# A change to a kernel

A Trainium2 kernel in raw Bass. Each change is traced through the code before it is run; then its result is given, and at the end why.

## The inputs

From the reference program:

~~~python
D_MODEL = 1024
BATCH = 1
SEQ = 512
DEPTH = 1
MLA_HEADS = 8
MLA_NOPE = 64
MLA_ROPE = 32
MLA_V = 64
MLA_Q_LORA = 512
MLA_KV_LORA = 256
DIL_HEADS = 8
DIL_HEAD_DIM = 64
DIL_PATTERNS = ((128, 1), (512, 4), (2048, 16))
DIL_WIDTH = DIL_HEADS * DIL_HEAD_DIM
MIX_WIDTH = MLA_HEADS * MLA_V + DIL_WIDTH
IN_COLS = MLA_Q_LORA + MLA_KV_LORA + MLA_ROPE + 3 * DIL_WIDTH
SPLITS = (MLA_Q_LORA,
          MLA_Q_LORA + MLA_KV_LORA,
          MLA_Q_LORA + MLA_KV_LORA + MLA_ROPE,
          MLA_Q_LORA + MLA_KV_LORA + MLA_ROPE + DIL_WIDTH,
          MLA_Q_LORA + MLA_KV_LORA + MLA_ROPE + 2 * DIL_WIDTH)
D_FF = 2816
CONV_WIDTH = 3
ROPE_THETA = 10000.0
EPS = 1e-6
Q_BLOCK = 128
NEG_INF = -1e30
DEPTH_2 = 2
MIX_WIDTH_2 = D_MODEL
DA_WIDTH = MIX_WIDTH_2 // 2
SC_WIDTH = MIX_WIDTH_2 // 4
LRU_WIDTH = MIX_WIDTH_2 - DA_WIDTH - SC_WIDTH
DA_HEAD_DIM = 64
DA_HEADS = DA_WIDTH // (2 * DA_HEAD_DIM)
NUM_BUCKETS = 32
MAX_DISTANCE = 128
SUBLN_EPS = 1e-5
SC_KERNEL = 3
def setup_inputs(seed=0):
    out = dict(first_inputs(seed))
    for name, value in second_inputs(seed + 1).items():
        if name != "x":
            out[name + "_2"] = value
    return out
def setup_inputs(seed=0):
    import zlib
    import numpy as np
    out = dict(_drawn_inputs(seed))
    spreads = {}
    factors = {'g_mix_norm': 5.883,
     'g_q_lat': 8.0,
     'g_kv_lat': 3.434,
     'g_mla_q_nope': 8.0,
     'g_mla_q_pe': 8.0,
     'g_mla_k_nope': 8.0,
     'g_mla_k_pe': 8.0,
     'g_dil_q': 8.0,
     'g_dil_k': 8.0,
     'b_conv': 4.054,
     'ffn1_norm_2': 4.244,
     'lam_k1_2': 5.199,
     'lam_k2_2': 8.0,
     'subln_gain_2': 20.081,
     'lru_conv_b_2': 113.392,
     'lru_ba_2': 200.0,
     'lru_bx_2': 200.0,
     'ffn2_norm_2': 6.284,
     'final_norm_2': 20.871,
     'lru_wa_2': 28.008,
     'lru_lambda_2': 25.312,
     'lru_conv_w_2': 8.0,
     'lru_wx_2': 8.0}
    for name, (base, spread) in spreads.items():
        noise = np.random.default_rng([zlib.crc32(name.encode()), seed]).standard_normal(out[name].shape)
        drawn = base * np.exp(spread * noise) if base else spread * noise
        out[name] = __import__('jax').numpy.asarray(drawn.astype(out[name].dtype))
    for name, factor in factors.items():
        out[name] = (out[name] * factor).astype(out[name].dtype)
    return out
~~~

## The kernel

This version passes the check below. Parts that the changes do not touch are left out, as marked.

~~~python
from contextlib import ExitStack
import math
import numpy as np
import concourse.bass as bass
from concourse import mybir
from concourse.alu_op_type import AluOpType as ALU
ACT = mybir.ActivationFunctionType
F32 = mybir.dt.float32
F32R = mybir.dt.float32r
I32 = mybir.dt.int32
P = 128
S = 512
D = 1024
DT = D // P
FF = 2816
FT = FF // P
HALF = FT // 2
UB = 16
# ... lines 19 to 21 left out
U_ADA, U_IN1, U_QB, U_KVB, U_O = 24, 10, 2, 1, 4
# ... lines 23 to 45 left out
COL, NCOL = column_plan()
# ... lines 47 to 57 left out
        self.per, self.marks, self.used, self.late = {}, {}, set(), ()
class Program:
# ... lines 60 to 86 left out
    def resolve_at(self, name, top, engine):
        for depth in range(top, -1, -1):
            if name in self.scopes[depth]:
                return self.scopes[depth][name]
            if depth:
                L = self.loops[depth - 1]
# ... lines 93 to 104 left out
    def wait(self, engine, *waits, apart=True):
        if self.dry:
            for w in waits:
                if not isinstance(w, Token):
                    self.resolve(w, engine)
            return
        e, latest = self.eng[engine], {}
        self.sem("spare_" + engine)
        for w in waits:
            for t in ([w] if isinstance(w, Token) else self.resolve(w, engine)):
                v = self.value(t)
                key = (t.sem, not isinstance(v, int), tuple(id(L) for L in t.loops if L.open))
                first = self.value(t) if isinstance(v, int) else self.first_turn(t)
                if key not in latest or latest[key][0] < first:
                    latest[key] = (first, v)
        by_register, waited = False, set()
        for (sem, register, _), (first, v) in sorted(latest.items(), key=lambda kv: kv[0][1]):
            if register:
                if sem in waited:
                    e.sem_inc(self.sem("spare_" + engine), 1)
                waited.add(sem)
                assert first > 0, (engine, sem, first)
                by_register = True
            elif v <= self.known.get((engine, sem), 0):
                continue
            else:
                self.known[engine, sem] = v
            e.wait_ge(self.sem(sem), v)
        if by_register and apart:
            e.sem_inc(self.sem("spare_" + engine), 1)
    def run(self, engine, make, *waits, sem=None, by=1, mark=None, apart=False):
        name = sem or engine
        self.sem(name)
        self.wait(engine, *waits, apart=apart or engine == "pool")
# ... lines 139 to 145 left out
    def mark(self, name, *tokens):
        self.scopes[-1][name] = list(tokens)
    def pe(self, make, *waits, **kw):
        return self.run("pe", make, *waits, **kw)
    def act(self, make, *waits, **kw):
        return self.run("act", make, *waits, **kw)
    def dve(self, make, *waits, **kw):
        return self.run("dve", make, *waits, **kw)
    def pool(self, make, *waits, **kw):
        return self.run("pool", make, *waits, **kw)
# ... lines 156 to 158 left out
    def loop(self, n, body, late=()):
        L, start, dry = Loop(n), dict(self.count), self.dry
        for real in ((False,) if dry else (False, True)):
            self.loops.append(L)
            self.scopes.append({})
            if not real:
                self.dry, L.i = True, 0
                body(0)
                self.dry = dry
                L.per = {k: v - start.get(k, 0) for k, v in self.count.items() if v != start.get(k, 0)}
                L.marks = dict(self.scopes[-1])
                for k in self.count:
                    self.count[k] = start.get(k, 0)
            else:
                self.loops.pop()
                scope = self.scopes.pop()
                L.i = 0
                left = sorted((e, n) for e, n in L.used if n in L.marks and not self.covered(L, n, e))
                L.late = tuple(u for u in late if u in left)
                for engine in sorted({e for e, _ in left}):
                    self.wait(engine, *(n for e, n in left if e == engine and (e, n) not in L.late))
                self.loops.append(L)
                self.scopes.append(scope)
                with self.nc.Fori(0, n) as i:
                    L.i = i
                    body(i)
            scope = self.scopes.pop()
            self.loops.pop()
            if not real and not dry:
                continue
        L.open = False
        for k, v in L.per.items():
            self.count[k] = start.get(k, 0) + n * v
        self.scopes[-1].update(scope)
def build(nc, wstream, x_in, pos_in, cols_in, layer_in, const_in, strip_in, bucket_in, rel_in, lru_in, y_out):
    scratch = nc.dram_tensor("bias_by_distance", (8, 640), F32, kind="Internal").ap()
    strips_dram = nc.dram_tensor("bias_strips", (8, P, S), F32, kind="Internal").ap()
    with ExitStack() as ctx:
# ... lines 197 to 208 left out
        ahi = place("ahi", [P, DT, S], F32R)
        alo = place("alo", [P, DT, S], F32R)
        big = top[0]
        hhi = place("hhi", [P, FT, S], F32R)
        hlo = place("hlo", [P, FT, S], F32R)
        def region(name, tile, shape, dt=F32):
            return place(name, shape, dt, at=big + int(tile * TILE))
# ... lines 216 to 222 left out
        sq = [place(f"sq{s}", [P, S]) for s in range(2)]
        tmp = [place(f"tmp{s}", [P, S]) for s in range(4)]
        rstd = place("rstd", [P, S])
        ps = ctx.enter_context(nc.psum_tensor("ps", [P, 8, S], F32))
        def C(name, w=P):
            return const[:, CONST[name]:CONST[name] + w]
        def col(name, j=0):
            return cols[:, COL[name] + j:COL[name] + j + 1]
# ... lines 231 to 234 left out
        EPS, SUB_EPS, HALF_PI = (small[:, n:n + 1] for n in range(3))
# ... lines 236 to 241 left out
        for e in ("act", "dve", "pe", "sp", "pool"):
            k.wait(e, Token("start", 1, ()), t_small)
# ... lines 244 to 249 left out
        k.sem("hi"), k.sem("use")
# ... lines 251 to 265 left out
        def split():
# ... lines 267 to 270 left out
            k.act(lambda e: e.activation(whi[s][:], raw[r][:], ACT.Copy), loaded,
                  *([count("use", g - 1)] if g >= 2 else []), sem="hi")
            k.dve(lambda e: e.tensor_tensor(wlo[s][:], raw[r][:], whi[s][:].bitcast(F32), ALU.subtract),
                  count("hi", g + 1), sem=f"free{r}")
# ... lines 275 to 279 left out
        def product(blocks, first=(), inputs=None, last_part=True):
            u = k.count["use"]
            s = u % 2
            v = u + ahead[s]
            if k.dry and inputs:
                k.wait("pe", *(inputs.values() if isinstance(inputs, dict) else inputs))
            def make(e):
                ins, seen = None, {blocks[0][-1]}
                for b, out, m, rhi, rlo, start, stop, n in blocks:
                    if inputs and n not in seen:
                        seen.add(n)
                        k.wait("pe", inputs[n])
                    ins = mm3(e, out, s, b, m, rhi, rlo, start, stop)
                return ins
            if inputs:
                first = [*first, inputs[blocks[0][-1]]]
            if last_part:
                k.pe(make, count(f"free{v % 2}", v // 2 + 1), *first, sem="use")
                split()
                return count("use", u + 1)
            return k.pe(make, count(f"free{v % 2}", v // 2 + 1), *first)
        def bank(b, m=P, n=S, lo=0):
            return ps[lo:lo + m, b, 0:n]
        def hilo(dst_hi, dst_lo, src, *waits, shift=None, mark=None):
            if shift is None:
                t1 = k.act(lambda e: e.activation(dst_hi(), src, ACT.Copy), *waits)
                t2 = k.dve(lambda e: e.tensor_tensor(dst_lo(), src, dst_hi().bitcast(F32), ALU.subtract), t1)
            else:
                t1 = k.act(lambda e: e.activation(dst_hi(), src, ACT.Identity, bias=shift), *waits)
                t2 = k.dve(lambda e: e.scalar_tensor_tensor(dst_lo(), src, shift, dst_hi().bitcast(F32),
# ... lines 310 to 313 left out
        def norm(src, n, width, gain, shift=None, dst=0, out=None, ready=(), clear=()):
            for j in range(n):
                t = k.act(lambda e: e.activation(sq[j % 2][:], src(j), ACT.Square), f"sq{j % 2}", *ready)
                k.pe(lambda e: e.matmul(bank(7), C("ones"), sq[j % 2][:], start=(j == 0), stop=(j == n - 1)),
                     t, "bank7", t_const, mark=f"sq{j % 2}")
            t = k.act(lambda e: e.activation(rstd[:], bank(7), ACT.Sqrt, bias=EPS, scale=1.0 / width),
                      f"sq{(n - 1) % 2}", "rstd", mark="bank7")
            t_r = k.dve(lambda e: e.reciprocal(rstd[:], rstd[:]), t)
            tokens = []
            for j in range(n):
                if out is not None:
                    t = k.dve(lambda e: e.scalar_tensor_tensor(out(j), src(j), gain(j), rstd[:], ALU.mult, ALU.mult),
                              t_r, *clear)
                    tokens.append(t)
                    continue
                b = j % 2
                t = k.dve(lambda e: e.scalar_tensor_tensor(tmp[b][:], src(j), gain(j), rstd[:], ALU.mult, ALU.mult),
                          t_r, f"tmp{b}")
                tokens.append(hilo(lambda: ahi[:, dst + j, :], lambda: alo[:, dst + j, :], tmp[b][:], t, *clear,
                                   shift=shift(j) if shift else None, mark=f"tmp{b}"))
            k.mark("rstd", t)
            return tokens
        def unit_of(banks, tokens=None, parts=None):
            parts = parts or (lambda kt: (ahi[:, kt, :], alo[:, kt, :]))
            return product([(kt * 2 + m, bank(banks[m]), P, *parts(kt), kt == 0, kt == DT - 1, kt)
                            for kt in range(DT) for m in range(2)], [f"bank{b}" for b in banks], tokens)
# ... lines 340 to 343 left out
        def wide(tokens, n_units, evac, after_first=None, parts=None):
            def chunk(c, j, tokens=None):
                banks = (2 * (c % 2), 2 * (c % 2) + 1)
                t = unit_of(banks, tokens, parts=parts)
                if tokens and c == 0 and after_first:
                    after_first()
                evac(j, banks, t)
                k.mark(f"a{c}", last("dve"))
            for c in range(2):
                chunk(c, 2 * c, tokens)
            if n_units == 4:
                for c in range(2):
                    chunk(c, 4 + 2 * c)
            elif n_units >= 6:
                k.loop(n_units // 2 - 1, lambda i: [chunk(c, i * 4 + (4 + 2 * c)) for c in range(2)])
            if n_units % 2:
                chunk(0, 2 * n_units - 2)
        def into(dst):
            def evac(j, banks, t):
                k.act(lambda e: e.activation(one(dst, j), bank(banks[0]), ACT.Copy), t, mark=f"bank{banks[0]}")
                k.dve(lambda e: e.tensor_copy(one(dst, j + 1), bank(banks[1])), t, mark=f"bank{banks[1]}")
            return evac
        def into_scaled(dst):
            def evac(j, banks, t):
                for m in range(2):
                    k.dve(lambda e: e.tensor_tensor(one(dst, j + m), bank(banks[m]), rstd[:], ALU.mult), t, "rstd",
                          mark=f"bank{banks[m]}")
            return evac
        def one(dst, j, rows=P, lo=0):
            if isinstance(j, int):
                return dst[lo:lo + rows, j, :]
            return dst[lo:lo + rows, bass.ds(j, 1), :].rearrange("p a n -> p (a n)")
        def clear_sum():
            k.dve(lambda e: e.memset(rstd[:], 0.0), "rstd", last("dve"), mark="sum")
        def residual(scale, gain=None):
            def evac(j, banks, t):
                for m in range(2):
                    tx = k.dve(lambda e: e.scalar_tensor_tensor(one(x, j + m), bank(banks[m]), scale(j + m), one(x, j + m),
                                                                ALU.mult, ALU.add), t, mark=f"bank{banks[m]}")
                    if gain:
                        split_input(j + m, gain, tx)
                    tq = k.act(lambda e: e.activation(sq[m][:], one(x, j + m), ACT.Square), tx, f"sq{m}", apart=True)
                    ts = k.dve(lambda e: e.tensor_tensor(rstd[:], rstd[:], sq[m][:], ALU.add), tq, "sum", mark="sum")
                    k.mark(f"sq{m}", ts)
            return evac
        def split_input(j, gain, t):
            t = k.act(lambda e: e.activation(one(ahi, j), one(x, j), ACT.Copy, scale=gain(j)), t, "ahi_read",
                      apart=True)
# ... lines 392 to 397 left out
        def down(scale, gain):
            clear_sum()
            def body(i):
                for c in range(2):
                    banks = (2 * c, 2 * c + 1)
# ... lines 403 to 408 left out
                    evac = residual(scale, gain)
# ... lines 410 to 414 left out
        def last(engine):
            return Token(engine, k.count[engine], tuple(k.loops))
        def used():
            return count("use", k.count["use"])
        def plain_pair(i, tokens=None, after_first=None):
# ... lines 420 to 423 left out
            for m in range(2):
                t = k.dve(lambda e: e.tensor_tensor(tmp[m][:], bank(m), rstd[:], ALU.mult), tg, f"tmp{m}", "rstd", mark=f"bank{m}")
                ts.append(k.act(lambda e: e.activation(tmp[m][:], tmp[m][:], ACT.Silu), t))
                ts[m] = k.pool(lambda e: e.tensor_tensor(tmp[m][:], tmp[m][:], rstd[:], ALU.mult), ts[m])
            tv = unit_of((2, 3), tokens)
            for m in range(2):
                t = k.dve(lambda e: e.tensor_tensor(tmp[m][:], tmp[m][:], bank(2 + m), ALU.mult), tv, ts[m],
                          mark=f"bank{2 + m}")
                hilo(lambda: one(hhi, i * 2 + m), lambda: one(hlo, i * 2 + m), tmp[m][:], t, mark=f"tmp{m}")
        def conv_pair(i, tokens=None, after_first=None):
            def conv(b, dst, off, t, name):
                j = i * 2 + off
                t = k.act(lambda e: e.activation(dst[:], bank(b), ACT.Identity, bias=dyn(cols, j + COL["b_conv"]),
                                                 scale=dyn(cols, j + COL["w_conv2"])), t, name)
                for d, w in ((1, "w_conv1"), (2, "w_conv0")):
                    t = k.dve(lambda e: e.scalar_tensor_tensor(dst[:, d:], bank(b, n=S - d), dyn(cols, j + COL[w]), dst[:, d:],
                                                               ALU.mult, ALU.add), t)
                k.mark(f"bank{b}", t)
                return t
            tg = unit_of((0, 1), tokens)
            ts = []
            for m in range(2):
                t = conv(m, tmp[m], m, tg, f"tmp{m}")
                ts.append(k.act(lambda e: e.activation(tmp[m][:], tmp[m][:], ACT.Silu), t))
            tv = unit_of((2, 3), tokens)
            for m in range(2):
                t = conv(2 + m, tmp[2 + m], FT + m, tv, f"tmp{2 + m}")
                t = k.dve(lambda e: e.tensor_tensor(tmp[m][:], tmp[m][:], tmp[2 + m][:], ALU.mult), t, ts[m],
                          mark=f"tmp{2 + m}")
                hilo(lambda: one(hhi, i * 2 + m), lambda: one(hlo, i * 2 + m), tmp[m][:], t, mark=f"tmp{m}")
        def feed_forward(pair_of, tokens, scale, gain, after_first=None):
            pair_of(0, tokens, after_first)
            k.loop(HALF - 1, lambda i: pair_of(i + 1))
            k.mark("hidden", last("act"), last("dve"))
            k.mark("ahi_read", used())
# ... lines 459 to 486 stand in the diff
        def scores_steps(q, key, d, lo, strip, scale, E, stat, slot, ready, t_strip=()):
            done = {}
            for i in (3, 2, 0, 1):
                b, off, _ = QAT[i]
                done[i] = k.pe(lambda e: e.matmul(ps[:, b, off:off + P * (i + 1)], q[lo:lo + d, P * i:P * (i + 1)],
                                                  key[lo:lo + d, 0:P * (i + 1)], start=True, stop=True),
                               *ready, f"bank{b}")
            done[2] = done[0]
            for i in (3, 2, 0, 1):
                b, off, at = QAT[i]
                tm = k.dve(lambda e: e.tensor_tensor_reduce(
                    out=E[:, at:at + P * (i + 1)], in0=ps[:, b, off:off + P * (i + 1)],
                    in1=strip[:, S - P * (i + 1):S], scale=scale, scalar=-3e38, op0=ALU.add, op1=ALU.max,
                    accum_out=stat[:, i:i + 1]), done[i], f"E{slot}", *t_strip, mark=f"bank{b}", apart=True)
            t = k.dve(lambda e: e.tensor_scalar(stat[:, 4:8], stat[:, 0:4], -1.0, None, ALU.mult), tm)
            yield
            for i in (3, 2, 0, 1):
                at = QAT[i][2]
                te = k.act(lambda e: e.activation(E[:, at:at + P * (i + 1)], E[:, at:at + P * (i + 1)], ACT.Exp,
                                                  bias=stat[:, 4 + i:5 + i], accum_out=stat[:, 8 + i:9 + i]), t)
            yield k.dve(lambda e: e.reciprocal(stat[:, 12:16], stat[:, 8:12]), te)
        def scores(*args):
            return list(scores_steps(*args))[-1]
        def mix_values(E, t_e, PT, vtok, dv, lo, t_v):
            tp = []
            for b, w, at in ((0, 512, 0), (1, 512, 512), (2, 256, 1024)):
                tb = (3, 4, 3)[b]
                def make(e):
                    for j in range(4):
                        if KAT[j][0] == b:
                            for i in range(j, 4):
                                src = QAT[i][2] + P * j
# ... lines 519 to 534 left out
        def weave(*plans):
            turn, live = 0, list(plans)
            while live:
                for plan in list(live):
                    if plan[0] <= turn and next(plan[1], "end") == "end":
                        live.remove(plan)
                turn += 1
        z1 = region("z1", 0, [P, 19, S])
        qt = region("qt", 19, [P, 8, S])
        kvt = region("kvt", 27, [P, 8, S])
        tables = [region(f"table{n}", 35 + n, [P, S]) for n in range(4)]
# ... lines 546 to 572 left out
        for h in range(8):
            b = 4 + h % 2
            t1 = k.pe(lambda e: e.matmul(bank(b), flip[:], hankel[:, h, :], start=True, stop=True), t, t_flip, f"flip{h % 2}")
# ... lines 576 to 584 left out
        for n, f in enumerate(("freq_dil", "freq_mla")):
            a, m, r, q = (angle[:, j, :] for j in range(4))
            cos, sin = tables[2 * n], tables[2 * n + 1]
# ... lines 588 to 593 left out
            t1 = k.act(lambda e: e.activation(sin[:], a, ACT.Sin), t)
            t = k.act(lambda e: e.activation(r, a, ACT.Abs), t)
            t = k.act(lambda e: e.activation(cos[:], r, ACT.Sin, bias=HALF_PI, scale=-1.0), t, mark="angle")
        t_tab = t
# ... lines 598 to 600 left out
        def ada(j, bank_of):
            rows, turned = bank_of
            for m in range(2):
                r, loaded, v = take()
                if not k.dry:
                    L = k.loops[-1] if k.loops else None
                    ada_at.extend((j if isinstance(j, int) else n, v + n * (L.per["take"] if L else 0), m)
                                  for n in range(L.n if L else 1))
                def make(e):
                    for kt in range(DT):
                        ins = e.matmul(ps[0:1, rows[m], 0:2 * P], small[:, 8 + kt:9 + kt], raw[r][:, 2 * kt:2 * kt + 2, :],
                                       start=(kt == 0), stop=(kt == DT - 1))
                    return ins
                t = k.pe(make, loaded, t_c, f"bank{rows[m]}", sem=f"free{r}")
                t = count(f"free{r}", k.count[f"free{r}"])
                k.dve(lambda e: e.tensor_copy(ada_row[:, m, :], ps[0:1, rows[m], 0:2 * P]), t, "ada_row", mark=f"bank{rows[m]}")
            def make(e):
                for n in range(4):
                    ins = e.matmul(ps[:, turned, n:n + 1], ada_row[0:1, n // 2, P * (n % 2):P * (n % 2) + P], ONE,
                                   start=True, stop=True)
                return ins
            t = k.pe(make, last("dve"), f"bank{turned}", mark="ada_row")
            k.dve(lambda e: e.tensor_tensor(dyn(mod, j * 4, 4), ps[:, turned, 0:4], dyn(cols, j * 4 + COL["b_ada"], 4), ALU.add),
                  t, mark=f"bank{turned}")
        k.loop(ADA_EARLY // 2, lambda i: ada(i, ((0, 1), 2)))
        t_mod = last("dve")
        def scaled_gain(n, g, c):
            t = k.dve(lambda e: e.tensor_scalar(gcol[:, 8 * n:8 * n + 8], mod[:, c:c + 8], 1.0, None, ALU.add), last("dve"))
            return k.dve(lambda e: e.tensor_tensor(gcol[:, 8 * n:8 * n + 8], gcol[:, 8 * n:8 * n + 8],
                                                   cols[:, COL[g]:COL[g] + 8], ALU.mult), t)
        t_g = scaled_gain(0, "g_mix", 8)
        for _ in range(2):
            split()
        tokens = norm(lambda j: x[:, j, :], DT, D, lambda j: gcol[:, j:j + 1], lambda j: mod[:, j:j + 1],
# ... lines 635 to 679 stand in the diff
        vtok = region("vtok", 5, [P, 4, P])
        qs = [region("qs0", 37.5, [P, S]), region("qs1", 38.5, [P, S])]
        ks = [region("ks0", 42, [P, S]), region("ks1", 43, [P, S])]
        stat = [place(f"stat{s}", [P, 16]) for s in range(2)]
        for e in ("act", "dve", "pool", "pe"):
            k.wait(e, *t_prep)
        for s in range(2):
            t_kpe = k.dve(lambda e: e.tensor_copy(ks[s][64:96, :], z1[64:96, 18, :]))
        def attend_heads(heads, strip, scale, i, dst, j_ada):
            st = []
            for s, (q, key, d, lo, t_qk, V, olo) in enumerate(heads):
                t = scores(q, key, d, lo, strip, scale, E[s], stat[s], s, t_qk, (t_strip, t_strip2))
                k.mark(f"QK{s}", last("pe"))
                for b in (3, 2, 0, 1):
                    at = QAT[b][2]
                    t2 = k.dve(lambda e: e.tensor_scalar(E[s][:, at:at + P * (b + 1)], E[s][:, at:at + P * (b + 1)],
                                                         stat[s][:, 12 + b:13 + b], None, ALU.mult), t)
                st.append(t2)
            for s, (q, key, d, lo, t_qk, V, olo) in enumerate(heads):
# ... lines 699 to 703 left out
                hilo(lambda: one(ahi, dst(i), 64, olo), lambda: one(alo, dst(i), 64, olo), o, t_o, mark="bank5")
            ada(i + j_ada, ((6, 7), 6))
        def mla(i):
            heads = []
            for s in range(2):
                t1 = k.pool(lambda e: e.tensor_copy(qs[s][0:96, :], one(qt, i * 2 + s, 96)), f"QK{s}")
                t2 = k.pool(lambda e: e.tensor_copy(ks[s][0:64, :], one(kvt, i * 2 + s, 64)))
                t3 = k.pool(lambda e: e.tensor_copy(sq[s][:], one(kvt, i * 2 + s)), f"V{s}")
# ... lines 712 to 724 left out
        def dil(i):
            t1 = k.pool(lambda e: e.tensor_copy(qs[0][:], one(z1, i + 6)), "QK0", "QK1")
            t2 = k.pool(lambda e: e.tensor_copy(ks[0][:], one(z1, i + 10)))
# ... lines 728 to 738 left out
            heads = [(qs[0], ks[0], 64, 64 * s, (t2,), values, 64 * s) for s in range(2)]
# ... lines 740 to 743 left out
        for e in ("pe", "act", "dve"):
            k.wait(e, last("dve"), last("act"), last("pe"))
# ... lines 746 to 749 left out
        tokens = []
# ... lines 751 to 760 left out
        for _ in range(U_PAD):
# ... lines 762 to 767 left out
        W = [region(f"W{n}", 39.5 + n, [P, S]) for n in range(4)] + [tmp[3]]
        stat4 = [stat, [place(f"stat{s}", [P, 16]) for s in range(2, 4)]]
        bd = place("bd", [P, 4, P])
        def head(h):
# ... lines 772 to 794 left out
            for i in (3, 2, 0, 1):
                at, w = QAT[i][2], P * (i + 1)
                t1 = k.dve(lambda e: e.tensor_scalar(E1[:, at:at + w], E1[:, at:at + w], stat1[:, 12 + i:13 + i],
                                                     None, ALU.mult), t)
            for i in (3, 2, 0, 1):
                at, w = QAT[i][2], P * (i + 1)
                t2 = k.dve(lambda e: e.scalar_tensor_tensor(E0[:, at:at + w], E0[:, at:at + w], stat0[:, 12 + i:13 + i],
# ... lines 802 to 817 left out
        def shifted(dst, src, taps, *waits, bias=None):
            if bias is not None:
                t = k.act(lambda e: e.activation(dst, src, ACT.Identity, bias=bias, scale=taps[0]), *waits)
            else:
                t = k.act(lambda e: e.activation(dst, src, ACT.Copy, scale=taps[0]), *waits)
# ... lines 823 to 826 left out
        def decay():
# ... lines 828 to 832 left out
            t1 = k.act(lambda e: e.activation(sc[2], sc[1], ACT.Ln), t)
# ... lines 834 to 843 left out
        def recurrence(f, t_sp, t_x, t_bd):
            nsp = small[:, 24 + f:25 + f]
            xr, r, g, a, th = (w[:] for w in W)
            t_xr = shifted(xr, z2[:, 12 + f, :], [lcol("lru_w", 2 * n + f) for n in (3, 2, 1, 0)], t_x, "W",
                           bias=lcol("lru_b", f))
# ... lines 849 to 854 left out
            t_a = k.act(lambda e: e.activation(a, r, ACT.Exp, scale=nsp), t_r, t_sp)
            t_t = k.act(lambda e: e.activation(th, r, ACT.Tanh, scale=nsp), t_r)
            t1 = k.pool(lambda e: e.tensor_tensor(g, g, xr, ALU.mult), t_i)
# ... lines 858 to 873 left out
        def gated(f, t_x):
            t = k.act(lambda e: e.activation(tmp[2][:], z2[:, 20 + f, :], ACT.Gelu_apprx_tanh), t_x, "tmp2")
            mixed[6 + f] = k.dve(lambda e: e.tensor_tensor(z2[:, 12 + f, :], tmp[2][:], z2[:, 12 + f, :], ALU.mult), t, rec[f],
                                 mark="tmp2")
        mixed, rec = {}, {}
        MIXED_AT = (0, 1, 2, 3, 14, 15, 12, 13)
        def mixed_parts(n):
            hi, lo = (4 + n, 8 + n) if n < 4 else (2 * n + 8, 2 * n + 9) if n < 6 else (n + 14, n + 16)
            return tuple(hhi[:, t, :] if t < FT else hlo[:, t - FT, :] for t in (hi, lo))
        def split_mixed(n):
            src = z2[:, MIXED_AT[n], :]
            hi, lo = mixed_parts(n)
            mixed[n] = hilo(lambda: hi, lambda: lo, src, mixed[n], *([mixed[4], mixed[5]] if n < 6 else [mixed[6], mixed[7], "E00"]))
        def layer(l):
            t_lc = k.dma("pool", "d_lc", lc[:], lambda: layer_in[bass.ds(l, 1)].rearrange("a p n -> (a p) n"),
                         last("act"), last("dve"), last("pe"))
            t_bd = k.dma("pool", "d_bd", bd[:], lambda: lru_in[bass.ds(l, 1)].rearrange("a p b n -> (a p) b n"))
            k.mark("lc", t_lc)
            feed_forward(plain_pair, down_inputs(), lambda j: 0.5, lambda j: dyn(lc, j + LCOL["mix"]), root)
            for n in range(2):
                t = k.dve(lambda e: e.tensor_tensor(small[0:64, 16 + n:17 + n], lc[0:64, LCOL["lam"] + 2 * n:LCOL["lam"] + 2 * n + 1],
                                                    lc[0:64, LCOL["lam"] + 2 * n + 1:LCOL["lam"] + 2 * n + 2], ALU.mult), t_lc)
            t_l = t
            wide(down_inputs(), 6, into_scaled(z2), root)
            t_q = last("dve")
            t = k.pe(lambda e: e.matmul(ps[:, 5, 0:2], C("ones")[0:64, :], small[0:64, 16:18], start=True, stop=True), t_l, "bank5")
            t = k.act(lambda e: e.activation(small[:, 18:20], ps[:, 5, 0:2], ACT.Exp), t, mark="bank5")
            t = k.dve(lambda e: e.tensor_tensor(small[:, 20:21], small[:, 18:19], small[:, 19:20], ALU.subtract), t)
            t = k.dve(lambda e: e.tensor_tensor(small[:, 20:21], small[:, 20:21], lcol("lam_init"), ALU.add), t)
            t = k.dve(lambda e: e.tensor_scalar(small[:, 21:22], small[:, 20:21], -1.0, None, ALU.mult), t)
# ... lines 904 to 911 stand in the diff
                    for m in range(2):
                        quarter_of(2 * m, (6, 7))
                        yield
                        t = quarter_of(2 * m + 1, (6, 7))
                        ready[2 * u + m] = k.dve(lambda e: e.tensor_tensor(z2[:, 2 * u + m, :], bank(6 + m), rstd[:], ALU.mult),
                                                 t, mark=f"bank{6 + m}")
                        yield
                skip()
                k.mark("ahi_read", used())
            def mixers():
                for f in range(2):
                    yield from recurrence(f, t_sp, ready[12 + f], t_bd)
                    yield
                yield
                for f in range(2):
                    yield from short_conv(f, ready[18 + f])
            def finish():
                for f in range(2):
                    gated(f, ready[20 + f])
# ... lines 931 to 937 stand in the diff
            feed_forward(plain_pair, down_inputs(), lambda j: 0.5, lambda j: dyn(lc, j + LCOL["next"]), root)
        k.loop(LAYERS, layer)
        root()
        for j in range(DT):
            k.dve(lambda e: e.scalar_tensor_tensor(x[:, j, :], x[:, j, :], col("final", j), rstd[:], ALU.mult, ALU.mult),
                  "rstd", last("act"))
        k.dma("sp", "d_out", y_out, x[:], last("dve"))
        nc.sync.wait_ge(k.sem("d_out"), 16)
        for s in range(2):
            nc.sync.wait_ge(k.sem(f"ld{s}"), 16 * (U_ALL // 2))
    return sorted(v for _, v, _ in ada_at)
def blocks_of(w, order):
    out = np.zeros((len(order), P, P), w.dtype)
    for n, b in enumerate(order):
        if b is not None:
            kt, c, width = b
            out[n, :, :width] = w[kt * P:(kt + 1) * P, c:c + width]
    return out
def wide_order(n, first=0):
    return [(kt, first + 256 * u + P * m, P) for u in range(n) for kt in range(DT) for m in range(2)]
def down_order():
    order = []
    for pair in range(4):
        for part in range(3):
            blocks = [(8 * part + kt, 256 * pair + P * m, P) for kt in range(min(8, FT - 8 * part)) for m in range(2)]
            order += blocks + [None] * (UB - len(blocks))
    return order
# ... lines 965 to 977 stand in the diff
            order = [(kt, 256 * j + P * m, P) for kt in range(DT) for m in range(2)]
            parts.append(blocks_of(a, order))
            parts.append(blocks_of(b, [(kt, c + off, w) for kt, c, w in order]))
    pairs(v["w_up"][0], v["w_up"][0], FF)
    parts.append(blocks_of(v["w_down"][0], down_order()))
    parts.append(np.zeros((U_PAD * UB, P, P), np.float32))
    tiles = list(range(12)) + [18, 19] + list(range(12, 18)) + [20, 21]
    in2 = [(kt, P * tiles[2 * u + m], P) for u in range(11) for kt in range(DT) for m in range(2)]
    for l in range(LAYERS):
        for n in (1, 2):
            if n == 2:
                parts.append(blocks_of(v["w_in_2"][l], in2 + [None] * UB))
                parts.append(blocks_of(v["w_out_2"][l], wide_order(4)))
            pairs(v[f"ffn{n}_gate_2"][l], v[f"ffn{n}_up_2"][l], 0)
            parts.append(blocks_of(v[f"ffn{n}_down_2"][l], down_order()))
    parts.append(np.zeros((2 * UB, P, P), np.float32))
    rest = np.concatenate(parts).reshape(-1, UB, P, P)
    ada = blocks_of(v["w_ada"][0], wide_order(U_ADA)).reshape(-1, UB, P, P)
    s = np.empty((U_ALL, UB, P, P), np.float32)
    s[ada_at] = ada
    s[np.setdiff1d(np.arange(U_ALL), ada_at)] = rest
# ... lines 999 to 1008 left out
def constants():
    ident = np.eye(P)
    ones = np.ones((P, P))
    blk64 = np.kron(np.eye(2), np.ones((64, 64)) / 64)
    blkq = np.zeros((P, P))
# ... lines 1014 to 1034 left out
    table = np.zeros((P, 1280 + P), np.float32)
# ... lines 1036 to 1039 left out
def kernel(**inputs):
# ... lines 1041 to 1043 left out
    const, strips, table = constants()
# ... lines 1045 to 1047 left out
    cols = columns_of(COL, NCOL, {
# ... lines 1049 to 1051 left out
        "g_dq": np.tile(v["g_dil_q"][0], 2), "g_dk": np.tile(v["g_dil_k"][0], 2), "g_ffn": v["g_ffn_norm"],
# ... lines 1053 to 1086 left out
    args = [nc.dram_tensor(name, shapes[name], mybir.dt.from_np(a.dtype), kind="ExternalInput").ap() for name, a in arrays.items()]
    args.append(nc.dram_tensor("y_out", (P, DT, S), F32, kind="ExternalOutput").ap())
# ... lines 1089 to 1092 left out
~~~

## The check

Each version is built for the chip and then run in the instruction-level simulator with its race detector on. The run must end, and the outputs must be finite and agree with the reference within bounds. A version can fail by a data race, a semaphore race, a deadlock, NaN or inf, wrong values, a read of memory that it has not written, or a refusal by the build. The simulator fills memory that was never written with NaN and refuses most reads of bytes that still belong to an earlier tile.

## Change 1, to the kernel above

~~~diff
--- before.py
+++ after.py
@@ -459,28 +459,28 @@
             for e in ("act", "dve"):
                 k.wait(e, "lc")
             down(scale, gain)
-        def head_norm(src, dst, rows, ones_name, gain, t_in, b, s, tables=None):
-            t = k.act(lambda e: e.activation(sq[s][0:rows, :], src(), ACT.Square), f"sq{s}", *t_in)
-            t = k.pe(lambda e: e.matmul(bank(b, rows), C(ones_name)[0:rows, 0:rows], sq[s][0:rows, :], start=True, stop=True),
-                     t, f"bank{b}", mark=f"sq{s}", apart=True)
-            t = k.act(lambda e: e.activation(sq[s][0:rows, :], bank(b, rows), ACT.Sqrt, bias=EPS[0:rows]), t)
-            t = k.dve(lambda e: e.reciprocal(sq[s][0:rows, :], sq[s][0:rows, :]), t)
-            y = tmp[s]
-            if tables is None:
-                t = k.dve(lambda e: e.scalar_tensor_tensor(dst(), src(), gain[0:rows], sq[s][0:rows, :], ALU.mult, ALU.mult), t)
-                k.mark(f"sq{s}", t)
-                k.mark(f"bank{b}", t)
-                return t
-            cos, sin, perm = tables
-            ty = k.dve(lambda e: e.scalar_tensor_tensor(y[0:rows, :], src(), gain[0:rows], sq[s][0:rows, :], ALU.mult, ALU.mult),
-                       t, f"tmp{s}")
-            t = k.pe(lambda e: e.matmul(bank(b, rows), C(perm)[0:rows, 0:rows], y[0:rows, :], start=True, stop=True), ty)
-            t2 = k.dve(lambda e: e.tensor_tensor(sq[s][0:rows, :], bank(b, rows), sin[0:rows, :], ALU.mult), t)
-            t1 = k.pool(lambda e: e.tensor_tensor(y[0:rows, :], y[0:rows, :], cos[0:rows, :], ALU.mult), t)
-            t = k.dve(lambda e: e.tensor_tensor(dst(), y[0:rows, :], sq[s][0:rows, :], ALU.add), t1, t2)
-            for name in (f"sq{s}", f"bank{b}", f"tmp{s}"):
+        def head_norm(tile, rows, ones_name, gain, t_in, s, table):
+            r, y = (w[0:rows, :] for w in slots[s])
+            t = k.act(lambda e: e.activation(r, tile, ACT.Square), f"sq{s}", t_in)
+            yield
+            t = k.pe(lambda e: e.matmul(bank(s, rows), C(ones_name)[0:rows, 0:rows], r, start=True, stop=True), t, f"bank{s}")
+            yield
+            t = k.act(lambda e: e.activation(r, bank(s, rows), ACT.Sqrt, bias=EPS[0:rows]), t)
+            yield
+            t = k.dve(lambda e: e.reciprocal(r, r), t)
+            t = k.dve(lambda e: e.scalar_tensor_tensor(tile if table is None else y, tile, gain, r, ALU.mult, ALU.mult), t)
+            if table is not None:
+                cos, sin, perm = table
+                yield
+                t = k.pe(lambda e: e.matmul(bank(s, rows), C(perm)[0:rows, 0:rows], y, start=True, stop=True), t)
+                yield
+                t2 = k.dve(lambda e: e.tensor_tensor(r, bank(s, rows), sin[0:rows, :], ALU.mult), t)
+                t1 = k.pool(lambda e: e.tensor_tensor(y, y, cos[0:rows, :], ALU.mult), t)
+                yield
+                t = k.dve(lambda e: e.tensor_tensor(tile, y, r, ALU.add), t1, t2)
+            for name in (f"sq{s}", f"bank{s}"):
                 k.mark(name, t)
-            return t
+            yield
         QAT = {3: (0, 0, 0), 2: (1, 0, 512), 0: (1, 384, 896), 1: (2, 0, 1024)}
         KAT = {0: (0, 0, 0), 1: (1, 0, 512), 3: (1, 384, 896), 2: (2, 0, 1024)}
         PACKED = 1280
@@ -635,45 +635,87 @@
                       ready=(t_x,), clear=(t_g,))
         k.wait("act", t_strips, t_g)
         k.wait("dve", t_strips)
-        wide(dict(enumerate(tokens)), U_IN1 - 1, into(z1))
-        t = product([(kt * 2, bank(2, 96), 96, ahi[:, kt, :], alo[:, kt, :], kt == 0, kt == DT - 1, kt)
-                     for kt in range(DT)], ["bank2"])
-        t_z = k.act(lambda e: e.activation(z1[0:96, 18, :], bank(2, 96), ACT.Copy), t, mark="bank2")
-        t_zd = last("dve")
-        tok_q = norm(lambda j: z1[:, j, :], 4, 512, lambda j: col("g_q_lat", j), ready=(t_z, t_zd), clear=(used(),))
-        for u in range(U_QB):
-            banks = range(4)
-            t = product([(kt * 4 + h, bank(h, 96), 96, ahi[:, kt, :], alo[:, kt, :], kt == 0, kt == 3, kt)
-                         for kt in range(4) for h in range(4)], [f"bank{b}" for b in banks], tok_q)
-            for h in range(4):
-                if h % 2:
-                    k.act(lambda e: e.activation(qt[0:96, 4 * u + h, :], bank(h, 96), ACT.Copy), t, mark=f"bank{h}")
+        q_parts = [(hlo[:, 5 + j, :], hlo[:, 9 + j, :]) for j in range(4)]
+        kv_parts = [(hhi[:, j, :], hhi[:, 2 + j, :]) for j in range(2)]
+        rms_q, rms_kv = region("rms_q", 39, [P, S]), region("rms_kv", 42, [P, S])
+        def latent(j, b, t, parts, gain, out, stat_bank):
+            n = len(parts)
+            hi, lo = parts[j]
+            th = k.act(lambda e: e.activation(hi, bank(b), ACT.Copy, scale=col(gain, j)), t)
+            tq = k.act(lambda e: e.activation(sq[j % 2][:], bank(b), ACT.Square), f"sq{j % 2}")
+            tl = k.dve(lambda e: e.scalar_tensor_tensor(lo, bank(b), col(gain, j), hi.bitcast(F32), ALU.mult, ALU.subtract), th, tq)
+            k.mark(f"bank{b}", tq, tl)
+            def add_up():
+                t = k.pe(lambda e: e.matmul(bank(stat_bank), C("ones"), sq[j % 2][:], start=(j == 0), stop=(j == n - 1)),
+                         tq, mark=f"sq{j % 2}")
+                if j == n - 1:
+                    t = k.act(lambda e: e.activation(out[:], bank(stat_bank), ACT.Sqrt, bias=EPS, scale=1.0 / (n * P)), t)
+                    k.mark(f"bank{stat_bank}", k.dve(lambda e: e.reciprocal(out[:], out[:]), t))
+            return add_up, tl
+        t = unit_of((4, 5), dict(enumerate(tokens)))
+        a = [latent(j, 4 + j, t, q_parts, "g_q_lat", rms_q, 3) for j in range(2)]
+        t = unit_of((6, 7))
+        for add_up, _ in a:
+            add_up()
+        a = [latent(2 + j, 6 + j, t, q_parts, "g_q_lat", rms_q, 3) for j in range(2)]
+        t = unit_of((4, 5))
+        for add_up, _ in a:
+            add_up()
+        t_q_lat = a[1][1]
+        kv_lat = [latent(j, 4 + j, t, kv_parts, "g_kv_lat", rms_kv, 2) for j in range(2)]
+        done = {}
+        def tiles(jobs, evac, first=()):
+            for n, (tile, rows, blocks) in enumerate(jobs):
+                b = 4 + tile % 4
+                for c in range(0, len(blocks), 4):
+                    t = product([(blk, bank(b, rows), rows, hi, lo, c + q == 0, c + q == len(blocks) - 1, 0)
+                                 for q, (blk, hi, lo) in enumerate(blocks[c:c + 4])],
+                                [f"bank{b}", *first], last_part=n == len(jobs) - 1 and c + 4 >= len(blocks))
+                    if c + 4 < len(blocks):
+                        yield
+                evac(tile, b, t)
+                yield
+        def products():
+            for u in range(U_QB):
+                yield from tiles([(4 * u + h, 96, [(kt * 4 + h, *q_parts[kt]) for kt in range(4)]) for h in range(4)],
+                                 q_out, (t_q_lat,))
+                if u == 0:
+                    for add_up, _ in kv_lat:
+                        add_up()
+            yield from tiles([(h, P, [(kt * 8 + h, *kv_parts[kt]) for kt in range(2)]) for h in range(8)],
+                             kv_out, (kv_lat[1][1],))
+            inputs = [(ahi[:, kt, :], alo[:, kt, :]) for kt in range(DT)]
+            for first in (6, 8, 10, 12, 18, 14, 16):
+                if first == 18:
+                    yield from tiles([(18, 96, [(kt * 2, *inputs[kt]) for kt in range(DT)])], z_out)
                 else:
-                    k.dve(lambda e: e.tensor_copy(qt[0:96, 4 * u + h, :], bank(h, 96)), t, mark=f"bank{h}")
-        tok_kv = norm(lambda j: z1[:, 4 + j, :], 2, 256, lambda j: col("g_kv_lat", j), dst=4, ready=(t_z, t_zd),
-                      clear=(t_z,))
-        t = product([(kt * 8 + h, bank(h if h < 7 else 7), P, ahi[:, 4 + kt, :], alo[:, 4 + kt, :], kt == 0, kt == 1, kt)
-                     for h in range(8) for kt in range(2)], [f"bank{b}" for b in range(8)], tok_kv)
-        for h in range(8):
-            if h % 2:
-                k.act(lambda e: e.activation(kvt[:, h, :], bank(h), ACT.Copy), t, mark=f"bank{h}")
-            else:
-                k.dve(lambda e: e.tensor_copy(kvt[:, h, :], bank(h)), t, mark=f"bank{h}")
-        t_a, t_d = last("act"), last("dve")
+                    yield from tiles([(first + m, P, [(kt * 2 + m, *inputs[kt]) for kt in range(DT)]) for m in range(2)], z_out)
+        def q_out(h, b, t):
+            done["q", h] = k.dve(lambda e: e.tensor_tensor(qt[0:96, h, :], bank(b, 96), rms_q[0:96, :], ALU.mult), t,
+                                 mark=f"bank{b}")
+        def kv_out(h, b, t):
+            done["kv", h] = k.dve(lambda e: e.tensor_tensor(kvt[:, h, :], bank(b), rms_kv[:], ALU.mult), t, mark=f"bank{b}")
+        def z_out(j, b, t):
+            rows = 96 if j == 18 else P
+            done["z", j] = k.act(lambda e: e.activation(z1[0:rows, j, :], bank(b, rows), ACT.Copy), t, mark=f"bank{b}")
         rot_q = (tables[2], tables[3], "permq")
         rot_d = (tables[0], tables[1], "perm64")
-        head_norm(lambda: z1[0:96, 18, :], lambda: z1[0:96, 18, :], 96, "blkq", col("g_k"), (t_a, t_d, t_tab), 4, 0, rot_q)
-        def prep_mla(i):
-            for s in range(2):
-                head_norm(lambda: one(qt, i * 2 + s, 96), lambda: one(qt, i * 2 + s, 96), 96, "blkq", col("g_q"),
-                          (t_a, t_d, t_tab), 4 + s, s, rot_q)
-                head_norm(lambda: one(kvt, i * 2 + s, 64), lambda: one(kvt, i * 2 + s, 64), 64, "blk64", col("g_k"),
-                          (), 4 + s, s)
-        k.loop(4, prep_mla)
-        def prep_dil(i):
-            for s, (base, g) in enumerate(((6, "g_dq"), (10, "g_dk"))):
-                head_norm(lambda: one(z1, i + base), lambda: one(z1, i + base), P, "blk64", col(g), (), 4 + s, s, rot_d)
-        k.loop(4, prep_dil)
+        slots = [(sq[0], tmp[0]), (sq[1], tmp[1]), (rstd, tmp[2]), (region("slot3", 43, [P, S]), tmp[3])]
+        jobs = [(("q", h), qt[0:96, h, :], 96, "blkq", "g_q", rot_q) for h in range(8)]
+        jobs += [(("kv", h), kvt[0:64, h, :], 64, "blk64", "g_k", None) for h in range(8)]
+        for j in range(4):
+            jobs += [(("z", 6 + j), z1[:, 6 + j, :], P, "blk64", "g_dq", rot_d)]
+        for j in range(4):
+            jobs += [(("z", 10 + j), z1[:, 10 + j, :], P, "blk64", "g_dk", rot_d)]
+        jobs += [(("z", 18), z1[0:96, 18, :], 96, "blkq", "g_k", rot_q)]
+        def head_norms(s):
+            for key, tile, rows, ones_name, gain, table in jobs[s::4]:
+                while key not in done:
+                    yield
+                yield from head_norm(tile, rows, ones_name, col(gain)[0:rows], done[key], s, table)
+        k.mark("sq2", *tokens)
+        k.wait("pool", t_tab)
+        weave((0, products()), *((1 + s, head_norms(s)) for s in range(4)))
         t_prep = (last("dve"), last("act"), last("pe"), last("pool"))
         E = [region(f"E{s}", 2.5 * s, [P, PACKED]) for s in range(2)]
         PT = region("PT", 35, [P, PACKED])
@@ -904,8 +946,6 @@
             k.dve(lambda e: e.tensor_tensor(small[:, 22:23], lcol("subln"), lcol("sub_scale"), ALU.mult))
             t_sp = decay()
             k.mark("decay", t_sp)
-            for e in ("pe", "act", "dve", "pool"):
-                k.wait(e, last("dve"), last("act"), last("pe"), used())
             ready = {}
             def projection():
                 for u in range(6, 11):
@@ -931,7 +971,12 @@
                 for n in (4, 5, 6, 7, 0, 1, 2):
                     yield
                     split_mixed(n)
-            weave((0, projection()), (0, head(0)), (6, head(1)), (12, head(2)), (18, head(3)), (8, mixers()), (22, finish()))
+            rest = projection()
+            for _ in range(4):
+                next(rest)
+            for e in ("pe", "act", "dve", "pool"):
+                k.wait(e, last("dve"), last("act"), t_q)
+            weave((0, rest), (0, head(0)), (4, head(1)), (8, head(2)), (12, head(3)), (6, mixers()), (20, finish()))
             split_mixed(3)
             clear_sum()
             wide(mixed, U_O, residual(lambda j: 1.0, lambda j: lcol("ffn2", j)), parts=mixed_parts)
@@ -965,13 +1010,13 @@
 def stream_of(v, ada_at):
     parts = []
     w = v["w_in"][0]
-    in1 = wide_order(3)
-    in1 += [(kt, 800 + 256 * u + P * m, P) for u in range(6) for kt in range(DT) for m in range(2)]
-    for kt in range(DT):
-        in1 += [(kt, 704, 96), None]
-    parts.append(blocks_of(w, in1))
+    parts.append(blocks_of(w, wide_order(3)))
     parts.append(blocks_of(v["w_q_b"][0], [(kt, 96 * (4 * u + h), 96) for u in range(2) for kt in range(4) for h in range(4)]))
     parts.append(blocks_of(v["w_kv_b"][0], [(kt, P * h, P) for kt in range(2) for h in range(8)]))
+    order = wide_order(4, 800)
+    for kt in range(DT):
+        order += [(kt, 704, 96), None]
+    parts.append(blocks_of(w, order + wide_order(2, 1824)))
     parts.append(blocks_of(v["w_o"][0], wide_order(4)))
     def pairs(a, b, off):
         for j in range(HALF):
~~~

### Trace

1. Diff in order.
 - `head_norm` becomes a generator over `slots[s]`, with PSUM `bank(s)` (0 to 3) and names `sq{s}`, `bank{s}`.
 - The first projection is rebuilt: `latent` with a deferred `add_up` (banks 4 to 7, statistics in banks 3 and 2, squares in `sq[0]`, `sq[1]`), then `tiles`/`products` on banks 4 to 7, then `weave` of `products()` with four `head_norms(s)`.
 - New regions are `rms_q` at 39, `rms_kv` at 42 and `slot3` at 43.
 - In `layer`, an all-engine wait is removed, and one with `last("dve"), last("act"), t_q` comes after four steps of `projection()`. The weave offsets shrink.
 - `stream_of` reorders the first-block weights.

2. Weight stream. Consumption is 3 units (latents), 2 (q), 1 (kv), tiles 6 to 13 in 4 units, tile 18 in 1, and tiles 14 to 17 in 2, total 13. The packed order is `wide_order(3)`, q_b, kv_b, `wide_order(4, 800)`, the 704 unit, `wide_order(2, 1824)`, also 13. Column 800 is 512+256+32 and 1824 is 800+1024. Block numbers match: `kt*2+m` in a wide unit, `kt*4+h` for q, `kt*8+h` for kv. Since `last_part` is true only on the final job of each unit, `use` advances once per unit.

3. Placement. `hlo` starts at tile 22, so `q_parts` covers tiles 27 to 34, exactly `kvt`. Does `kv_out` overwrite q operands still being read? It waits for its own kv product on PE. Matmuls start and complete in program order as the Trainium skill's TensorE page states, and q products precede kv products, so they are finished. `kv_parts` covers tiles 0 to 3, while `z_out` writes 6 to 18. `slot3` ends at tile 44, the end of `hlo`. The placement of the angle tiles is left out, so nothing is claimed about it.

4. Latent evacuation. ACT reads the bank twice (`th`, `tq`) and DVE reads it with waits on `th, tq`, so the two engines do not meet in the bank. `k.mark(f"bank{b}", tq, tl)` covers both for the next product. The q statistics are emitted after the following unit: `add_up` reads `sq[j % 2]` and marks `sq{j % 2}`, and the next `latent` Square waits on that name. The two q pairs are therefore correctly protected.

5. The kv pair differs. `kv_lat = [latent(j, 4 + j, t, kv_parts, ...) for j in range(2)]` squares bank 4 into `sq[0]` and bank 5 into `sq[1]`. Its `add_up` calls are not made there; they sit in `products()` after `yield from tiles(...)` for u = 0. Until they run, `sq0` and `sq1` still name the second q pair's PE reads. Can anything take `sq[0]` before that? `slots[0]` is `(sq[0], tmp[0])` and `slots[1]` is `(sq[1], tmp[1])`.

6. Weave by hand. Each q tile has 4 blocks, so `c + 4 < len(blocks)` is false and each tile costs one yield.
 - Turn 0: `products` emits q0, and `q_out` sets `done["q", 0]`.
 - Turn 1: `products` emits q1. Plan 1 starts and finds its key. It emits ACT Square of q0 into `sq[0]`, waiting on `sq0` (old PE read) and the DVE token.
 - Turn 2: q2. Slot 0 emits its PE matmul from `sq[0]` into bank 0. Slot 1 emits ACT Square into `sq[1]`.
 - Turn 3: q3 and its `split()`. Slot 0 emits ACT Sqrt, writing `sq[0]`. Slot 1 emits its PE matmul from `sq[1]`. Slot 2 emits Square into `rstd`.
 - Turn 4: `products` resumes first, leaves the u = 0 tiles and now calls both kv `add_up`s. PE reads `sq[0]` and `sq[1]` into bank 2, waiting only on the old `tq`. Then q4 follows.

 The kv squares were already overwritten in turns 1 and 2. Even on a favourable schedule `rms_kv` would be built from the wrong rows, including rows 96 to 127 left over from the latent.

7. Is the turn 4 PE read ordered with the turn 3 ACT Sqrt into `sq[0]`? From the ACT side, Sqrt waits on slot 0's matmul of turn 2, which precedes `add_up` on PE, so the write need not follow the read. From the PE side, work after the turn 2 matmul is the q3 product (waiting on `bank7`, a weight `free` count and `t_q_lat`), slot 1's matmul (waiting on slot 1's Square, emitted before Sqrt on ACT), then `add_up` (waiting on `tq`, older still). None of these reaches the Sqrt. The weight split of turn 3 is also emitted before Sqrt. The pair is unordered in both directions.

8. More such pairs. In turn 4, slot 0 emits `reciprocal(r, r)` on DVE, again writing `sq[0]` behind only the Sqrt token. Slot 1 emits ACT Sqrt into `sq[1]`, waiting only on its own turn 3 matmul, so it does not follow the j = 1 `add_up` read. The marks that `add_up` leaves on `sq0` and `sq1` are not consulted by these writes, since only the first Square of `head_norm` waits on the name.

9. Bank 2 itself: slot 2's first matmul comes later in turn 4 than `add_up` and waits on `bank2`, marked by the kv reciprocal. Bank 3 is similarly marked before slot 3 starts. `tmp` slots are reused only after the closing `sq{s}` mark. For `rstd`, `k.mark("sq2", *tokens)` covers the norm's readers.

10. Layer hunk: `next(rest)` four times puts the first projections ahead of the joint wait. Most of `head()` is left out, so its region overlaps cannot be decided here.

11. Weighing. The riskiest access is the delayed kv statistics read of `sq[0]`/`sq[1]`. The emission order that takes those buffers away is fixed by the offsets 1 and 2 against turn 4. It forecasts both an unordered PE read against ACT and DVE writes and a wrong `rms_kv`. The race detector should meet the unordered pair during the run, before any output comparison, so a data race is expected first, with wrong values as the alternative.

Verdict before the run: it fails with a data race (chance of passing: 4 in 100).

### Result

The version failed with a data race.

~~~text
RaceCondition: Single-core race (core 0)
WRITE(sq0_67) without proper synchronization with prior op READ(sq0_67) which is PE instruction #298, but this WRITE is only synchronized with PE instructions through #296.
Prior Instruction I-715 :  PE Matmult out=[dt.float32@ps_set+1024:[[4096, 128], [1, 512]]] in=[dt.float32@sq0_67_set:[[512, 128], [1, 512]], dt.float32@const_60_set+128:[[768, 128], [1, 128]]] start_tensor_calc=True stop_tensor_calc=False tile_size=(128, 128) tile_position=(0, 0)  update:S[s_pe]++1
Current Instruction I-710 : ACT Activation wait:S[s_pe]>=30 out=[dt.float32@sq0_67_set:[[512, 96], [1, 512]]] in=[dt.float32@ps_set:[[4096, 96], [1, 512]], dt.float32@small_65_set:[[32, 96], [1, 1]], 1, 0] func=ActivationFunctionType.Sqrt  update:S[s_act]++1
~~~

## Trying a fix

Step 7 found this pair: I-715 is the j = 0 kv `add_up` reading `sq0_67` into bank 2, I-710 is slot 0's Sqrt, covered only through PE #296, not #298. Calling both kv `add_up`s before the q tiles orders those reads, and step 8's, ahead of each first Square.

~~~diff
--- before.py
+++ after.py
@@ -677,10 +677,9 @@
                 yield
         def products():
+            for add_up, _ in kv_lat:
+                add_up()
             for u in range(U_QB):
                 yield from tiles([(4 * u + h, 96, [(kt * 4 + h, *q_parts[kt]) for kt in range(4)]) for h in range(4)],
                                  q_out, (t_q_lat,))
-                if u == 0:
-                    for add_up, _ in kv_lat:
-                        add_up()
             yield from tiles([(h, P, [(kt * 8 + h, *kv_parts[kt]) for kt in range(2)]) for h in range(8)],
                              kv_out, (kv_lat[1][1],))
~~~

Both sums are now emitted in turn 0, so the first Squares of slots 0 and 1 find `sq0` and `sq1` naming the kv reads and wait for them. `rms_kv` gets whole squares, and its reciprocal precedes every `q_out` on DVE, whose bank marks the kv products await. No count or space changes. The remaining risk is a hidden fault: left-out region placements, or the shortened waits and offsets in `layer`. Chance of passing: 80 in 100.

The patched version passed the check.

The pass confirms that early marks on `sq0` and `sq1` cure the fault within the simulator; the patched version was not run on a chip. The patch gives up deferring the kv sums behind the four q tiles of `u == 0`, while the weave and its offsets stay. The q statistics need no such move, since their `add_up`s already precede the next `latent` calls. The `layer` hunk was not tested alone.

## Why change 1 failed

The rule comes from the code: a name protects only readers marked, or covered by a token marked, before the writer resolves it. Before the change, `norm` marked each statistics read of `sq` right after its Square, and every `head_norm` was emitted later. A chip would be harmed too: slot 0's Square precedes its matmul, hence the kv read on in-order PE, so `rms_kv` sums head data in rows 0 to 95 even when the race goes well (not run).

The trace in hindsight. Steps 5 to 7 decided it: the deferred `add_up`, turns 1 to 4 by hand, and the very pair that was reported. Step 8 is false. In turn 4 both `add_up` calls are emitted before the slots run, and the j = 1 call puts an ACT Sqrt into `rms_kv` that waits on its PE matmul, then a DVE reciprocal that waits on that Sqrt. Slot 1's ACT Sqrt and slot 0's DVE reciprocal come later on the same in-order queues, so both follow the two kv reads. Of the writes that steps 7 and 8 name, only slot 0's Sqrt of turn 3, emitted before those calls, is unordered. Step 11 carries the same error where it forecasts an unordered DVE write. Step 6 is wrong in one clause: the q heads write only rows 0 to 95, so rows 96 to 127 of `sq[0]` and `sq[1]` still hold the kv squares, which are the right values there.

The wrong `rms_kv` of step 6 has the same origin as the race, and the patched version removes it too. Its pass also settles, for the simulator only, the angle tile placement left open in step 3 and the layer hunk of step 10, both of which rested on left-out lines. Wrong values as first outcome were never observed, since the race stopped the run.

To carry over. When a read of a shared scratch buffer is deferred into a closure and called inside interleaved generators, count the turns and check that the read is emitted, and its name marked, before the next owner of the same buffer resolves that name, or that another wait puts that owner's write after the read.
